# A change to a kernel

A Trainium2 kernel in raw Bass. Each change is traced through the code before it is run; then its result is given, and at the end why.

## The inputs

From the reference program:

~~~python
D_MODEL = 1024
BATCH = 1
SEQ = 256
DEPTH = 4
N_MIXERS = 3
N_A_LAYERS = (DEPTH + 2) // 3
N_B_LAYERS = (DEPTH + 1) // 3
N_C_LAYERS = DEPTH // 3
RMS_EPS = 1e-6
CONV_W = 3
NA_HEAD_DIM = 64
NA_HEADS = D_MODEL // NA_HEAD_DIM
GRID_W = 64
NA_MAX_ROWS = 8
NA_COLS = 16
NA_QCOLS = 16
NA_SPAN = NA_QCOLS + NA_COLS
HYENA_ORDER = 2
HYENA_BANDS = 16
HYENA_EMB = 1 + 2 * HYENA_BANDS
HYENA_FILTER_HIDDEN = 64
HYENA_DECAY_TARGET = 1e-2
HYENA_FAST_DECAY = 0.3
HYENA_SLOW_DECAY = 1.5
FFN_HIDDEN = ((8 * D_MODEL + 3 * 256 - 1) // (3 * 256)) * 256
DEPTH_2 = 1
N_META = 16
CHUNK = 128
META_PAD = (-N_META) % CHUNK
RET_HEADS = 8
RET_DK = 64
RET_DV = 128
RET_QK_W = RET_HEADS * RET_DK
RET_V_W = RET_HEADS * RET_DV
MLA_HEADS = 8
MLA_Q_RANK = 384
MLA_KV_RANK = 256
MLA_NOPE = 64
MLA_ROPE = 32
MLA_DV = 64
MLA_QK = MLA_NOPE + MLA_ROPE
D_FF = ((-(-8 * D_MODEL // 3) + 255) // 256) * 256
ROPE_BASE = 10000.0
GN_EPS = 1e-5
D_IN = int(sum(SPLIT_SIZES))
def setup_inputs(seed=0):
    out = dict(first_inputs(seed))
    for name, value in second_inputs(seed + 1).items():
        if name != "x":
            out[name + "_2"] = value
    return out
def setup_inputs(seed=0):
    import zlib
    import numpy as np
    out = dict(_drawn_inputs(seed))
    spreads = {}
    factors = {'b_q_norm_g': 8.0,
     'b_k_norm_g': 8.0,
     'b_rpb': 8.0,
     'c_short_b': 7.004,
     'c_f_b1': 8.0,
     'c_f_b2': 8.0,
     'c_f_freq': 8.0,
     'norm_mix_w_2': 8.0,
     'ret_gn_w_2': 8.0,
     'mla_q_norm_w_2': 8.0,
     'mla_kv_norm_w_2': 8.0,
     'norm_ffn_w_2': 7.53}
    for name, (base, spread) in spreads.items():
        noise = np.random.default_rng([zlib.crc32(name.encode()), seed]).standard_normal(out[name].shape)
        drawn = base * np.exp(spread * noise) if base else spread * noise
        out[name] = __import__('jax').numpy.asarray(drawn.astype(out[name].dtype))
    for name, factor in factors.items():
        out[name] = (out[name] * factor).astype(out[name].dtype)
    return out
~~~

## The kernel

This version passes the check below. Parts that the changes do not touch are left out, as marked.

~~~python
import math
from contextlib import ExitStack
import numpy as np
import concourse.bass as bass
from concourse import mybir
F32 = mybir.dt.float32
F32R = mybir.dt.float32r
ALU = mybir.AluOpType
ACT = mybir.ActivationFunctionType
AXX = mybir.AxisListType.X
P = 128
D = 1024
C = D // P
SEQ, META = 256, 16
L = SEQ + META
# ... lines 16 to 56 left out
class Phase:
    def __init__(self, name, panels, k, panel0, tile0, bank0, tiles, block0):
        self.name, self.n, self.k, self.p0, self.t0, self.b0 = name, panels, k, panel0, tile0, bank0
# ... lines 60 to 83 left out
HC = 512
# ... lines 85 to 100 left out
def build(nc, a, out):
# ... lines 102 to 116 left out
    hyx = overlay("hyx", [("ab", [P, 2, 2, HC], F32), ("ut", [P, 2, HC], F32)])
# ... lines 118 to 133 left out
    filt_hid = sb("filt_hid", [P, SEQ])
    bank = [ctx.enter_context(nc.psum_tensor(f"bank{i}", [P, 512], F32)) for i in range(8)]
    start = overlay("start", [("conv", [P, 40 * 256], F32), ("filt_in", [EMB, SEQ + P], F32),
                              ("filt_w2", [FHID, P], F32), ("filt_x", [P, SEQ], F32)])
    filt_in, filt_w2, filt_x = start["filt_in"], start["filt_w2"], start["filt_x"]
    ffn = overlay("ffn", [("hh", [P, FC, L], F32R), ("hl", [P, FC, L], F32R)])
    Y = [("yh", [P, C, L], F32R), ("yl", [P, C, L], F32R)]
    cm = overlay("conv", Y + [("c", [P, C, SEQ], F32), ("cv", [P, C, SEQ], F32), ("cu", [P, 2, SEQ + 2], F32)])
    at = overlay("att", Y + [("qkv", [P, 24, SEQ], F32), ("sq", [P, 4, SEQ], F32), ("km", [NH, SEQ], F32),
                             ("kt", [NH, SEQ], F32), ("kr", [NH, SEQ], F32), ("qm", [P, 2 * NH], F32),
                             ("qt", [P, 2 * NH], F32), ("qr", [P, 2 * NH], F32), ("gain", [P, 1], F32),
                             ("bias", [P, 8, 4, P], F32), ("tab", [P, NATAB], F32), ("s", [P, 3, 4, P], F32),
                             ("pt", [P, 2, 4, P], F32), ("vt", [P, 8, 4, P], F32), ("mx", [P, 3, 4], F32),
                             ("sm", [P, 3, 4], F32), ("rs", [P, 3, 4], F32)])
    hy = overlay("hy", Y + [("z", [P, 24, SEQ], F32), ("rawz", [P, 2, SEQ + 2], F32), ("t1", [P, HC], F32),
                            ("pad", [P, 2 * FC * L - 2 * C * L - 24 * SEQ - 2 * (SEQ + 2) - HC], F32),
                            ("H", [P, 2, 4, HC], F32), ("frY", [P, 4, HC], F32),
                            ("fdft", [P, 2, 2 * SEQ], F32), ("hdft", [P, 4 * P], F32), ("idft", [P, 4, SEQ], F32),
                            ("decay", [P, 2, HC], F32), ("w3", [P, 2, HC], F32), ("inv", [P, 2, HJ], F32)]) | hyx
    rt_parts = Y + [("t", [P, 24, L], F32), ("yc", [P, RH, SEQ], F32), ("var", [P, RH, SEQ], F32),
                    ("ge", [P, SEQ + RH * RW], F32), ("sd", [P, 2, 3, SEQ], F32)]
    rt = overlay("ret", rt_parts + [("vt", [P, 3, D], F32), ("tab", [P, NRTAB], F32)])
    rx = overlay("rel", rt_parts + [("rel", [P, 2, RW], F32), ("e2", [P, 2, RW], F32), ("lg", [P, 2, RH], F32),
                                    ("dec", [P, 2, RH], F32)])
    RETY = [("retyh", [P, C, L], F32R), ("retyl", [P, C, L], F32R)]
    ML0 = RETY + [("yh", [P, 4, L], F32R), ("yl", [P, 4, L], F32R)]
    gate_rows = rt["ge"][:, 0:16 * SEQ].rearrange("p (j n) -> p j n", j=16)
    latents = rt["t"][:, 8:14, :]
    keys_roped = rt["t"][:, 14:16, :]
    def decay_of(h):
        return rt["ge"][:, SEQ + RW * h:SEQ + RW * h + RW]
    def flat(t):
        return t[:].rearrange("p a b -> p (a b)")[:, 0:MH * MDV]
    mla_vt = [flat(silu), flat(square), flat(gate)]
    latent_sq = [silu[:, 0, :], silu[:, 1, :], square[:, 0, :], square[:, 1, :], gate[:, 0, :]]
    latent_rr = [sumsq, root]
    uv = [rt["t"][:, 4 * i:4 * i + 2, :].rearrange("p a b -> p (a b)")[:, 0:MH * MDV] for i in range(2)]
    ml = overlay("mla", ML0 + [("c", [P, 6, L], F32), ("kr", [P, 2, L], F32),
                               ("q", [P, 2, SEQ], F32), ("pad", [P, 8 * L - 2 * SEQ], F32),
                               ("res", [P, C, SEQ], F32), ("qraw", [P, SEQ], F32), ("k", [P, 2, L], F32),
                               ("mx", [P, 3, 2], F32), ("sm", [P, 3, 2], F32), ("rs", [P, 3, 2], F32),
                               ("pad2", [P, RH * SEQ - SEQ - 2 * L - 18], F32), ("g", [P, 16, SEQ], F32),
                               ("uq", [P, 3, MH * MQK], F32), ("uk", [P, 2, MH * NOPE], F32),
                               ("pad3", [P, SEQ + RH * RW + 6 * SEQ + 3 * D - 16 * SEQ - 3 * MH * MQK - 2 * MH * NOPE],
                                F32), ("tab", [P, NMTAB], F32)]) | mlx
    def filter_parts(n):
        if n == 1:
            return [hya["ab"][:, p] for p in range(2)]
        return [hy["ab"][:, p] if n else hy["H"][:, 1, 2 * p:2 * p + 2, :] for p in range(2)]
    def magnitudes(n):
        return hy["H"][:, n % 2, 0:2, :]
    def spectrum_bank(n, i):
        return bank[(0, 1, 2, 0)[i] + (0 if n >= 2 else 4)]
    hya = overlay("hya", [("ab", [P, 2, 2, HC], F32), ("ut", [P, 2, HC], F32)])
    def turned_values(u):
        return hy["ut"] if u else hya["ut"]
    def turn_bank(u, r):
        return bank[r + (2 if u else 4)]
    def back_bank(u, j):
        return bank[j + (4 if u == 3 else 0)]
    def sum_bank(n):
        return bank[3 if n >= 2 else 7]
    pair = gate[:].rearrange("p a b -> p (a b)")[:, 0:HC]
    mg = overlay("mrg", ML0 + [("yh2", [P, C, L], F32R), ("yl2", [P, C, L], F32R), ("r", [P, C, SEQ], F32)])
    def v(name, m=0):
        return vec[:, bass.ds(VEC[name] + m, 1)]
    def k_(name, n, rows=P):
        return con[0:rows, CON[name]:CON[name] + n]
    ident, ones = k_("ident", P), k_("ones", P)
    A = slice(META, L)
    B = slice(0, L)
    Q = slice(0, SEQ)
    def roped_cols(i):
        return A if i < 4 else B
    def latent_cols(g):
        return Q if g == 0 else B
    loaded = [sem(f"panel_loaded{i}") for i in range(RING)]
    start_loaded = sem("start_loaded")
    filt_loaded = sem("filt_loaded")
    panel_hi, panel_lo, panel_used = sem("panel_hi"), sem("panel_lo"), sem("panel_used")
    bank_free = sem("proj_bank_free")
    x_hi, x_lo = sem("x_hi"), sem("x_lo")
    norm_total, root_ready, rinv_ready = sem("norm_total"), sem("root_ready"), sem("rinv_ready")
    squared, sum_added = sem("squared"), sem("sum_added")
    gate_silu, hid_ready, hid_hi, hid_lo = sem("gate_silu"), sem("hid_ready"), sem("hid_hi"), sem("hid_lo")
    y_ready, y_hi, y_lo = sem("y_ready"), sem("y_hi"), sem("y_lo")
    dve_chain, act_chain, pool_chain = sem("dve_chain"), sem("act_chain"), sem("pool_chain")
    eps_set = sem("eps_set")
    filt_ps, filt_arg, filt_sin = sem("filt_ps"), sem("filt_arg"), sem("filt_sin")
    bias_loaded, bias_masked = sem("bias_loaded"), sem("bias_masked")
    na = {s: sem(f"na_{s}") for s in ("loaded", "squared", "sums", "k_root", "k_inv", "spread", "k_ready", "q_root",
                                      "q_ready", "vps", "vt", "scores", "biased", "exp", "p", "turned", "pt", "out")}
    hs = {s: sem(f"hy_{s}") for s in ("tables", "decay_in", "filter_in", "ws", "F", "ab", "abs", "am", "norm", "inv", "Hps", "even",
                                      "wings", "turned", "ut", "U", "Y", "back", "z")}
    re = {s: sem(f"ret_{s}") for s in ("loaded", "tab", "lg", "e", "E", "silu", "rot", "roped", "vps", "vt", "scores",
                                       "sd", "yps", "squared", "yc", "vps2", "var", "rr")}
# ... lines 230 to 255 left out
    def _(sp):
# ... lines 257 to 262 left out
        def panels(ph, first, n):
            src, width = (a["w8"], K8 * P) if ph.k == K8 else (a["w11"], K11 * P)
            def one(i, j):
                p = ph.p0 + first + j + 4 * i
                slot = (ph.p0 + first + j) % RING
                if ph.p0 + first >= RING:
                    sp.wait_ge(panel_lo, p - RING + 1)
                sp.dma_start(raw[:, slot, 0:width], src[ph.block0 + first + j + 4 * i]).then_inc(loaded[slot], 16)
            if n >= 8:
                with sp.Fori(0, n // 4) as i:
                    for j in range(4):
                        one(i, j)
                for j in range(n % 4):
                    one(n // 4, j)
            else:
                for j in range(n):
                    one(0, j)
        def filter_weights(n):
            half, order = n % 2, n // 2
            for r in range(2):
                sp.dma_start(hy["w3"][FHID * r:FHID * r + FHID, :, :],
                             a["filt_w3"][:, 2 * order:2 * order + 2, half * HC:(half + 1) * HC])\
                    .then_inc(hs["filter_in"], 16)
        def filter_decay(n):
            half = n % 2
            sp.dma_start(hy["decay"][:], a["decay"][:, :, half * HC:(half + 1) * HC]).then_inc(hs["decay_in"], 16)
        for name in ORDER:
            ph = PH[name]
            if name == "in0":
                panels(ph, 0, 4)
                panels(ph, 4, 20)
            elif name == "up0":
                panels(ph, 0, 8)
                sp.dma_start(at["tab"][:], a["att_tab"]).then_inc(na["loaded"], 16)
                for q in range(4):
                    panels(ph, 8 + 4 * q, 4)
                    sp.dma_start(at["bias"][:, 2 * q:2 * q + 2], a["bias"][:, 2 * q:2 * q + 2]).then_inc(bias_loaded, 16)
                panels(ph, 24, ph.n - 24)
            elif name == "up1":
                panels(ph, 0, 8)
                sp.wait_ge(y_lo, YBASE["in1"] + C)
                sp.dma_start(hy["hdft"][:], a["hdft"]).then_inc(hs["tables"], 16)
                panels(ph, 8, 4)
                filter_weights(0)
                panels(ph, 12, 4)
                filter_decay(0)
                panels(ph, 16, 4)
                sp.dma_start(hy["idft"][:], a["idft"]).then_inc(hs["tables"], 16)
                for r in range(2):
                    panels(ph, 20 + 4 * r, 4)
# ... lines 313 to 325 stand in the diff
            elif name == "out2":
                sp.wait_ge(hs["ab"], 4)
                filter_decay(2)
                panels(ph, 0, 4)
                sp.wait_ge(hs["ws"], 3)
                filter_weights(3)
                sp.wait_ge(hs["ab"], 6)
                filter_decay(3)
                panels(ph, 4, 4)
            elif name == f"down{DEPTH - 1}":
                sp.wait_ge(panel_used, PH[f"up{DEPTH - 1}"].p0)
                sp.dma_start(rx["rel"][:], a["ret_rel"]).then_inc(re["loaded"], 16)
                sp.dma_start(rx["dec"][:], a["decays"].broadcast_to([P, 2, RH])).then_inc(re["loaded"], 16)
                sp.dma_start(rt["tab"][:], a["ret_tab"]).then_inc(re["tab"], 16)
                panels(ph, 0, ph.n)
            elif name == "in_gate":
                panels(ph, 0, 4)
                sp.wait_ge(re["vps"], 8)
                sp.wait_ge(re["roped"], 8)
                sp.dma_start(ml["tab"][:], a["mla_tab"]).then_inc(ms["tab"], 16)
                panels(ph, 4, 4)
                panels(ph, 8, 3)
                sp.wait_ge(re["scores"], 2)
                for i in range(2):
                    sp.dma_start(uv[i], a["uv"][:, i, :]).then_inc(ms["uv"], 16)
                panels(ph, 11, 5)
                sp.wait_ge(re["yps"], RH)
                sp.wait_ge(re["sd"], RH)
                sp.dma_start(ml["uq"][:], a["uq"]).then_inc(ms["loaded"], 16)
                sp.dma_start(ml["uk"][:], a["uk"]).then_inc(ms["loaded"], 16)
            else:
                panels(ph, 0, ph.n)
        for m in range(C):
            sp.wait_ge(out_ready, m + 1)
            sp.dma_start(out[:, m, :], x[:, m, A]).then_inc(stored, 16)
        sp.wait_ge(stored, 16 * C)
    @block.tensor
    def _(pe):
        def panel(ph, i, j, hi, lo, cols, ready, place=None):
            slot = (ph.p0 + j) % RING
            pe.wait_ge(panel_lo, ph.p0 + j + 1 + 4 * i)
            if ph.name == "mla_out":
                groups = [(2 * j, range(4)), (2 * j + 1, range(4))]
            elif ph.k == K11:
                groups = [(j // 2, range(K11 * (j % 2), K11 * (j % 2) + K11))]
# ... lines 371 to 373 left out
            for tile, ks in groups:
# ... lines 375 to 377 left out
                elif ph.k == K11 and j % 2 == 0:
                    pe.wait_ge(bank_free, ph.t0 + tile + 3 + 2 * i)
                elif ph.k == K8:
# ... lines 381 to 511 left out
                mm.then_inc(na["out"], 1)
            def out_slices(k0, n):
                po = PH["out1"]
                if k0 == 0:
                    pe.wait_ge(bank_free, tiles_out(ph))
                    pe.wait_ge(panel_lo, po.p0 + 2)
                for k in range(k0, k0 + n):
                    pe.wait_ge(y_lo, YBASE["in1"] + k + 1)
                    for j in range(2):
                        slot = (po.p0 + j) % RING
                        ps = bank[(po.b0 + j) % 4][:, 0:SEQ]
                        wc = slice(k * P, (k + 1) * P)
                        pe.matmul(ps, whi[:, slot, wc], at["yh"][:, k, A], start=k == 0, stop=False)
                        pe.matmul(ps, whi[:, slot, wc], at["yl"][:, k, A], start=False, stop=False)
                        mm = pe.matmul(ps, wlo[:, slot, wc], at["yh"][:, k, A], start=False, stop=k == C - 1)
                        if k == C - 1:
                            mm.then_inc(panel_used, 1)
            first_panels(ph, xh, xl, A, (x_lo, C * norm), norm, A)
            pe.wait_ge(na["loaded"], 16)
            for m in range(2, 16):
                panel(ph, 0, m, xh, xl, A, None)
                if m >= 2:
                    head_sums(m - 2)
                for k in {12: range(4), 14: range(4, 6), 15: range(6, 8)}.get(m, ()):
                    spread(k)
            for t in range(12):
                if t < 8:
                    panel(ph, 0, 16 + t, xh, xl, A, None,
                          (ATT_V[t % 2], ph.t0 + 16 + t + (1 if t < 2 else 3)))
                if t == 0:
                    head_sums(14)
                    head_sums(15)
                if 1 <= t <= 8:
                    turn_values(t - 1)
                    scores(t - 1)
                if 3 <= t <= 10:
                    turn_weights(t - 3)
                if t >= 9:
                    out_slices(2 * t - 18, 2)
                if 4 <= t:
                    weigh_values(t - 4)
            out_slices(6, 2)
            for j in range(2, 8):
                panel(PH["out1"], j // 4, j % 4, at["yh"], at["yl"], A, None)
        def hyena(norm):
# ... lines 557 to 567 stand in the diff
                        rows = slice(FHID * part, FHID * part + FHID)
                        mm = pe.matmul(bank[4 + 2 * part + r][:], filt_hid[rows, r * P:(r + 1) * P], pair[rows, :],
                                       start=True, stop=True)
# ... lines 571 to 576 stand in the diff
                    for r in range(2):
                        mm = pe.matmul(sum_bank(n)[:, j:j + 1], magnitudes(n)[:, r, j * P:(j + 1) * P], ones[:, 0:1],
                                       start=r == 0, stop=r == 1)
                mm.then_inc(hs["norm"], 1)
            def filter_spectra(n, which=range(4)):
                for i in which:
                    if i == 3:
                        pe.wait_ge(hs["even"], 2 * n + 1)
                    pe.matmul(spectrum_bank(n, i)[:], hy["hdft"][:, i * P:(i + 1) * P],
# ... lines 586 to 593 stand in the diff
                    pe.wait_ge(hs["z"], HJ * (u - 1))
                for r in range(2):
                    for j in range(HJ):
                        mm = pe.transpose(turn_bank(u, r)[:, j * P:(j + 1) * P],
                                          hy["z"][:, HJ * (u % 2) + j, r * P:(r + 1) * P], ident)
                mm.then_inc(hs["turned"], 1)
            def out_slices(ks):
                po = PH["out2"]
                for k in ks:
                    pe.wait_ge(y_lo, YBASE["in2"] + k + 1)
                    for j in range(3):
                        if k == 0:
                            pe.wait_ge(panel_lo, po.p0 + j + 1)
                            pe.wait_ge(bank_free, po.t0 + j + 1)
                        slot = (po.p0 + j) % RING
                        ps = bank[(po.b0 + j) % 4][:, 0:SEQ]
                        wc = slice(k * P, (k + 1) * P)
                        pe.matmul(ps, whi[:, slot, wc], hy["yh"][:, k, A], start=k == 0, stop=False)
                        pe.matmul(ps, whi[:, slot, wc], hy["yl"][:, k, A], start=False, stop=False)
                        mm = pe.matmul(ps, wlo[:, slot, wc], hy["yh"][:, k, A], start=False, stop=k == C - 1)
                        if k == C - 1:
                            mm.then_inc(panel_used, 1)
            ph = PH["in2"]
            first_panels(ph, xh, xl, A, (x_lo, C * norm), norm, A)
            for j in range(2, 4):
                panel(ph, 0, j, xh, xl, A, None)
            def spectra(u):
                pe.wait_ge(hs["ut"], u + 1)
                if u in (1, 2):
                    pe.wait_ge(hs["ab"], 2 * u + 4)
                for i, f in enumerate((0, 2, 1, 3)):
                    for r in range(2):
                        mm = pe.matmul(bank[4 + f][:], hy["fdft"][:, r, f * P:(f + 1) * P], turned_values(u)[:, r, :],
                                       start=r == 0, stop=r == 1)
                    if i % 2:
                        mm.then_inc(hs["U"], 1)
            def back(u):
                pe.wait_ge(hs["Y"], 2 * u + 2)
                pe.wait_ge(hs["wings"], min(u + 2, 4))
                for j in range(HJ):
                    if j == 2 and u < 3:
                        pe.wait_ge(hs["ut"], u + 2)
                    for i in range(4):
                        mm = pe.matmul(back_bank(u, j)[:, 0:SEQ], hy["frY"][:, i, j * P:(j + 1) * P], hy["idft"][:, i, :],
                                       start=i == 0, stop=i == 3)
# ... lines 639 to 661 stand in the diff
            back(0)
            for u in range(1, 4):
                spectra(u)
                if u < 3:
                    filter_sums(u + 1)
                    filter_spectra(u + 1)
                if u < 2:
                    filters(u + 2)
                if u < 3:
                    turn(u + 1)
                else:
                    pe.wait_ge(hs["z"], HJ * u)
                    out_slices(range(0, HJ))
                back(u)
            out_slices(range(HJ, C))
            for j in range(3, 8):
                panel(PH["out2"], j // 4, j % 4, hy["yh"], hy["yl"], A, None)
        def retention_in(norm):
            ph = PH["in_ret"]
            first_panels(ph, xh, xl, A, (x_lo, C * norm), norm, B)
            for j in range(2, 4):
                panel(ph, 0, j, xh, xl, A, None)
            with pe.Fori(1, 4) as i:
                for j in range(4):
                    panel(ph, i, j, xh, xl, B, None)
            with pe.Fori(4, 6) as i:
                for j in range(4):
                    panel(ph, i, j, xh, xl, A, None)
        def retention():
            panel(PH["in_mla"], 0, 0, xh, xl, A, None)
            pe.wait_ge(bank_free, tiles_out(PH["in_ret"]))
            pe.wait_ge(re["tab"], 16)
            rot = rt["tab"][:, RTAB["rot"]:RTAB["rot"] + P]
            centre = rt["tab"][:, RTAB["center"]:RTAB["center"] + P]
            for i in range(8):
                if i >= 2:
                    pe.wait_ge(re["roped"], i - 1)
                cols = roped_cols(i)
                pe.matmul(bank[4 + i % 2][:, 0:cols.stop - cols.start], rot, rt["t"][:, i, cols], start=True,
                          stop=True).then_inc(re["rot"], 1)
                if i >= 2:
                    pe.wait_ge(re["vt"], i - 1)
                for r, (t0, tn) in enumerate(JT):
                    mm = pe.matmul(bank[6 + i % 2][0:tn, r * P:(r + 1) * P], rt["t"][:, 8 + i, t0:t0 + tn], centre,
                                   start=True, stop=True)
# ... lines 707 to 842 left out
        for layer, kind in enumerate(KINDS):
            if kind == "attention":
                attention(norm)
            elif kind == "hyena":
# ... lines 847 to 852 left out
            bufs = {"conv": cm, "attention": at, "hyena": hy}[kind]
# ... lines 854 to 871 left out
    def steps(eng, ph, first, n, step, chain=None, per=0, ahead=4, loop=True):
# ... lines 873 to 895 left out
    def _(act):
# ... lines 897 to 908 left out
        def only_split(ph, first=0, n=None):
# ... lines 910 to 928 left out
        def first_taps(ph, first, n):
            def step(i, j, k):
                m = j + 4 * i
                split_hi(ph, first, i, j, k)
                if ph.name == "in2":
                    act.wait_ge(bank_free, ph.t0 + j + 5 + 4 * i)
                    src, dst, bias = hy["rawz"][:, j % 2, 0:SEQ], hy["z"][:, m, :], v("c_bias", m)
# ... lines 936 to 975 left out
                    nc.scalar.activation(at["kt"][:], bank[4][0:NH, 0:SEQ], ACT.Sqrt,
                                         bias=eps[0:NH, 0:1]).then_inc(na["k_root"], 1)
            for t in range(11):
                if t == 1:
                    act.wait_ge(na["sums"], 16)
                    nc.scalar.activation(at["qt"][:], bank[5][:, 0:2 * NH], ACT.Sqrt,
                                         bias=eps[:, 0:1]).then_inc(na["q_root"], 1)
                if t < 8:
                    split_hi(ph, 16, 0, t, K8)
                c = t - 1
                if 0 <= c < 8:
                    act.wait_ge(na["vps"], c + 1)
                    nc.scalar.copy(at["vt"][:, c].rearrange("p a b -> p (a b)"), bank[7][:]).then_inc(na["vt"], 1)
                u = t - 1
                if 0 <= u < 8:
                    act.wait_ge(na["biased"], u + 1)
                    for i in range(4):
                        e = nc.scalar.activation(at["s"][:, u % 3, i, :], at["s"][:, u % 3, i, :], ACT.Exp,
                                                 bias=at["mx"][:, u % 3, i:i + 1], scale=-1.0,
                                                 accum_out=at["sm"][:, u % 3, i:i + 1])
                    e.then_inc(na["exp"], 1)
                u = t - 3
                if 0 <= u < 8:
                    act.wait_ge(na["turned"], u + 1)
                    if u >= 2:
                        act.wait_ge(na["out"], u - 1)
                    nc.scalar.copy(at["pt"][:, u % 2].rearrange("p a b -> p (a b)"), bank[6][:]).then_inc(na["pt"], 1)
        def hyena():
            def magnitudes_of(n):
                act.wait_ge(hs["ab"], 2 * n + 2)
                for part in range(2):
                    ab = nc.scalar.activation(hy["H"][:, n % 2, 2 * part:2 * part + 2, :], filter_parts(n)[part],
                                              ACT.Abs)
                ab.then_inc(hs["abs"], 1)
            def even_parts(n):
                act.wait_ge(hs["norm"], n + 1)
                for part in range(2):
                    act.wait_ge(hs["Hps"], 4 * n + 2 * part + 1)
                    nc.scalar.copy(hy["H"][:, n % 2, 2 * part + 1, :],
                                   spectrum_bank(n, 2 * part)[:]).then_inc(hs["even"], 1)
            def turned(u):
                act.wait_ge(hs["turned"], u + 1)
                nc.scalar.copy(turned_values(u)[:, 0, :], turn_bank(u, 0)[:])
                nc.scalar.copy(turned_values(u)[:, 1, :], turn_bank(u, 1)[:]).then_inc(hs["ut"], 1)
# ... lines 1020 to 1035 stand in the diff
                turned(u + 1)
                if u < 2:
                    magnitudes_of(u + 2)
        def decay(h):
            if h >= 2:
                act.wait_ge(re["E"], h - 1)
            nc.scalar.activation(decay_of(h), rx["rel"][:, 0, :], ACT.Exp, scale=rx["lg"][:, 0, h:h + 1])
            nc.scalar.activation(rx["e2"][:, h % 2, :], rx["rel"][:, 1, :], ACT.Exp,
                                 scale=rx["lg"][:, 1, h:h + 1]).then_inc(re["e"], 1)
        def retention_in():
            ph = PH["in_ret"]
            only_split(ph, 0, 4)
            act.wait_ge(re["loaded"], 32)
            nc.scalar.activation(rx["lg"][:], rx["dec"][:], ACT.Exp).then_inc(re["lg"], 1)
            only_split(ph, 4, 4)
            act.wait_ge(re["lg"], 2)
            for g in range(4):
                decay(2 * g)
                decay(2 * g + 1)
                only_split(ph, 8 + 4 * g, 4)
        def retention():
            act.wait_ge(bank_free, tiles_out(PH["in_ret"]))
            act.wait_ge(re["E"], RH)
            for i in range(8):
                act.wait_ge(re["vps"], i + 1)
                nc.scalar.copy(rt["vt"][:, 0:2, i * P:(i + 1) * P],
                               bank[6 + i % 2][:, 0:2 * P].rearrange("p (a b) -> p a b", a=2))
                nc.scalar.copy(rt["vt"][0:JT[2][1], 2, i * P:(i + 1) * P],
                               bank[6 + i % 2][0:JT[2][1], 2 * P:3 * P]).then_inc(re["vt"], 1)
                if i < 6:
                    split_hi(PH["in_mla"], 0, i // 4, i % 4, K8)
                if 2 <= i < 7:
                    c, cols = i - 2, latent_cols(0 if i - 2 < QR // P else 1)
                    act.wait_ge(bank_free, PH["in_mla"].t0 + c + 5)
                    nc.scalar.activation(latent_sq[c][:, cols], latents[:, c, A if c < QR // P else B],
                                         ACT.Square).then_inc(ms["squared"], 1)
            for g in range(2):
                act.wait_ge(ms["mean"], g + 1)
                nc.scalar.activation(latent_rr[g][:, latent_cols(g)], (mean_sq, newton)[g][:, latent_cols(g)],
                                     ACT.Ln).then_inc(ms["ln"], 1)
            act.wait_ge(ms["ln"], 2)
            for g in (1, 0):
                rr = latent_rr[g][:, latent_cols(g)]
                nc.scalar.activation(rr, rr, ACT.Exp, scale=-0.5).then_inc(ms["rr"], 1)
            for m in range(8):
# ... lines 1081 to 1163 left out
        for layer, kind in enumerate(KINDS):
# ... lines 1165 to 1175 left out
            elif kind == "attention":
# ... lines 1177 to 1220 left out
    def _(dve):
# ... lines 1222 to 1265 left out
        def scaled(ph, first, n, dst, keep=None):
# ... lines 1267 to 1424 left out
        def wing_weights(n):
            dve.wait_ge(hs["filter_in"], 32 * (n + 1))
            V.scalar_tensor_tensor(out=pair, in0=hy["w3"][:, 1, :], scalar=con[:, CON["sign"]:CON["sign"] + 1],
                                   in1=hy["w3"][:, 0, :], op0=ALU.mult, op1=ALU.add).then_inc(hs["ws"], 1)
        def hyena():
            ph = PH["in2"]
            link(V.memset(hy["rawz"][:], 0.0))
            def conv_step(i, j, k):
                m = j + 4 * i
                rz, z = hy["rawz"][:, j % 2], hy["z"][:, m, :]
# ... lines 1435 to 1440 left out
                    link(V.scalar_tensor_tensor(out=z, in0=rz[:, t:t + SEQ],
                                                scalar=vec[:, bass.ds(VEC["c_conv"] + t * 24 + m, 1)], in1=z,
                                                op0=ALU.mult, op1=ALU.add))
            def decayed(n):
                dve.wait_ge(hs["decay_in"], 16 * (n + 1))
                for r in range(2):
                    dve.wait_ge(hs["F"], 2 * n + r + 1)
                    for part in range(2):
                        e = V.tensor_tensor(filter_parts(n)[part][:, r, :], bank[4 + 2 * part + r][:],
                                            hy["decay"][:, r, :], ALU.mult)
                    e.then_inc(hs["ab"], 1)
            def filter_magnitudes(n):
                dve.wait_ge(hs["abs"], n + 1)
                H = hy["H"][:, n % 2]
                link(V.memset(H[0:1, 2, :], 0.0))
                V.tensor_tensor(magnitudes(n), H[:, 0:2, :], H[:, 2:4, :], ALU.max).then_inc(hs["am"], 1)
            def inverse_sum(n):
                dve.wait_ge(hs["norm"], n + 1)
                V.reciprocal(hy["inv"][:, n % 2, :], sum_bank(n)[:, 0:HJ]).then_inc(hs["inv"], 1)
            def wings(n):
                H = hy["H"][:, n % 2]
                dve.wait_ge(hs["even"], 2 * n + 1)
                dve.wait_ge(hs["Hps"], 4 * n + 2)
                V.tensor_tensor(H[:, 0, :], H[:, 1, :], spectrum_bank(n, 1)[:], ALU.add)
                V.tensor_tensor(H[:, 1, :], H[:, 1, :], spectrum_bank(n, 1)[:], ALU.subtract)
                dve.wait_ge(hs["even"], 2 * n + 2)
                dve.wait_ge(hs["Hps"], 4 * n + 4)
                V.tensor_tensor(H[:, 2, :], H[:, 3, :], spectrum_bank(n, 3)[:], ALU.add)
                V.tensor_tensor(H[:, 3, :], spectrum_bank(n, 3)[:], H[:, 3, :],
                                ALU.subtract).then_inc(hs["wings"], 1)
            def multiply(n, which=range(2)):
                H, Yv = hy["H"][:, n % 2], hy["frY"]
                dve.wait_ge(hs["wings"], n + 1)
                for f in which:
                    dve.wait_ge(hs["U"], 2 * n + f + 1)
                    ur, us = bank[4 + f][:], bank[6 + f][:]
                    hc, hsn = H[:, f, :], H[:, 2 + f, :]
                    V.tensor_tensor(Yv[:, f, :], ur, hc, ALU.mult)
                    link(V.tensor_tensor(hy["t1"][:], us, hsn, ALU.mult))
                    link(V.tensor_tensor(Yv[:, f, :], Yv[:, f, :], hy["t1"][:], ALU.subtract))
                    V.tensor_tensor(Yv[:, 2 + f, :], us, hc, ALU.mult)
                    link(V.tensor_tensor(hy["t1"][:], ur, hsn, ALU.mult))
                    V.tensor_tensor(Yv[:, 2 + f, :], Yv[:, 2 + f, :], hy["t1"][:], ALU.add).then_inc(hs["Y"], 1)
                    dve.wait_ge(hs["Y"], 2 * n + f + 1)
# ... lines 1485 to 1511 stand in the diff
                    multiply(n)
                if n in (1, 2):
                    inverse_sum(n + 1)
                    wings(n + 1)
                if n < 2:
                    decayed(n + 2)
                for j in range(HJ):
                    cc = half * HJ + j
                    t = up[:, j % 2, 0:SEQ]
                    z = hy["z"]
                    link(V.tensor_scalar(t, z[:, cc, :], v("c_skip", order * C + cc), None, ALU.mult))
                    dve.wait_ge(hs["inv"], n + 1)
                    dve.wait_ge(hs["back"], 4 * n + j + 1)
                    link(V.scalar_tensor_tensor(out=t, in0=back_bank(n, j)[:, 0:SEQ], scalar=hy["inv"][:, n % 2, j:j + 1],
                                                in1=t, op0=ALU.mult, op1=ALU.add))
                    dst = z[:, cc, :] if order == 0 else hid[:, j % 2, 0:SEQ]
                    V.tensor_tensor(dst, z[:, 8 * (order + 1) + cc, :], t, ALU.mult).then_inc(hs["z"], 1)
                    dve.wait_ge(hs["z"], 4 * n + j + 1)
                    if order:
                        y_from_bank(hy, cc, dst, A, YBASE["in2"])
                if n == 0:
                    wing_weights(3)
                if n < 2:
                    filter_magnitudes(n + 2)
        def retention():
            ph = PH["in_ret"]
            def decay_product(h):
                dve.wait_ge(re["e"], h + 1)
                V.tensor_tensor(decay_of(h), decay_of(h), rx["e2"][:, h % 2, :], ALU.mult).then_inc(re["E"], 1)
            dve_steps(ph, 0, 4, scaled(ph, 0, 4, lambda j, m: rt["t"][:, m, A]))
            dve.wait_ge(re["lg"], 1)
            V.tensor_scalar(rx["lg"][:], rx["lg"][:], -1.0, None, ALU.mult).then_inc(re["lg"], 1)
            dve_steps(ph, 4, 4, scaled(ph, 4, 4, lambda j, m: rt["t"][:, 4 + m, :]))
            for g in range(4):
                f = 8 + 4 * g
                dve_steps(ph, f, 4, scaled(ph, f, 4, lambda j, m, f=f: rt["t"][:, f + m, B if f < 16 else A]))
                decay_product(2 * g)
                decay_product(2 * g + 1)
            dve.wait_ge(re["tab"], 16)
            cos, sin = (rt["tab"][:, RTAB[s]:RTAB[s] + L] for s in ("cos", "sin"))
            ph_mla = PH["in_mla"]
            latent_tile = scaled(ph_mla, 0, 6, lambda j, m: latents[:, m, A if m < QR // P else B])
            for i in range(8):
                dve.wait_ge(re["rot"], i + 1)
# ... lines 1556 to 1697 left out
        for layer, kind in enumerate(KINDS):
            if kind == "hyena":
                wing_weights(0)
# ... lines 1701 to 1706 left out
            elif kind == "attention":
# ... lines 1708 to 1747 left out
def shape_constants():
# ... lines 1749 to 1766 left out
    def rope(rows, half, first):
        inv = (f(10000.0) ** (-np.arange(half, dtype=f) / f(half))).astype(f)
        ang = (np.arange(L, dtype=f)[:, None] * inv[None]).astype(f)
# ... lines 1770 to 1877 left out
~~~

## The check

Each version is built for the chip and then run in the instruction-level simulator with its race detector on. The run must end, and the outputs must be finite and agree with the reference within bounds. A version can fail by a data race, a semaphore race, a deadlock, NaN or inf, wrong values, a read of memory that it has not written, or a refusal by the build. The simulator fills memory that was never written with NaN and refuses most reads of bytes that still belong to an earlier tile.

## Change 1, to the kernel above

~~~diff
--- before.py
+++ after.py
@@ -313,13 +313,13 @@
                     sp.dma_start(hy["fdft"][:, r], a["fdft"][:, r]).then_inc(hs["tables"], 16)
                 panels(ph, 28, ph.n - 28)
             elif name == "in2":
-                panels(ph, 0, 8)
+                panels(ph, 0, 9)
                 sp.wait_ge(hs["ws"], 1)
                 filter_weights(1)
-                panels(ph, 8, 5)
+                panels(ph, 9, 1)
                 sp.wait_ge(hs["ab"], 2)
                 filter_decay(1)
-                panels(ph, 13, 5)
+                panels(ph, 10, 8)
                 sp.wait_ge(hs["ws"], 2)
                 filter_weights(2)
                 panels(ph, 18, 6)
@@ -557,11 +557,10 @@
             def filters(n):
                 pe.wait_ge(hs["ws"], n + 1)
                 if n == 1:
-                    pe.wait_ge(hs["Y"], 2)
+                    pe.wait_ge(hs["ab"], 2)
                 for r in range(2):
                     if n == 2:
-                        pe.wait_ge(hs["wings"], 2)
-                        pe.wait_ge(hs["inv"], 2)
+                        pe.wait_ge(hs["Y"], r + 1)
                     elif n == 3:
                         pe.wait_ge(hs["Y"], 2 * (n - 2) + r + 1)
                     for part in range(2):
@@ -571,6 +570,12 @@
                     mm.then_inc(hs["F"], 1)
             def filter_sums(n):
                 pe.wait_ge(hs["am"], n + 1)
+                if n < 2:
+                    pe.wait_ge(hs["ab"], 4)
+                    pe.wait_ge(hs["tables"], 64)
+                if n == 1:
+                    pe.wait_ge(hs["wings"], 1)
+                    pe.wait_ge(hs["inv"], 1)
                 if n >= 2:
                     pe.wait_ge(hs["z"], HJ * (n - 1))
                 for j in range(HJ):
@@ -586,8 +591,8 @@
                               filter_parts(n)[i // 2][:, i % 2, :], start=True, stop=True).then_inc(hs["Hps"], 1)
             def turn(u):
                 if u == 0:
-                    pe.wait_ge(hs["wings"], 1)
-                    pe.wait_ge(hs["inv"], 1)
+                    pe.wait_ge(hs["wings"], 2)
+                    pe.wait_ge(hs["inv"], 2)
                 if u >= 2:
                     pe.wait_ge(hs["even"], 2 * u + 2)
                     pe.wait_ge(hs["inv"], u + 1)
@@ -639,23 +644,15 @@
                     mm.then_inc(hs["back"], 1)
             for p in range(4, 24):
                 panel(ph, p // 4, p % 4, xh, xl, A, None)
-                if p == 4:
-                    filters(0)
-                elif p == 9:
-                    pe.wait_ge(hs["tables"], 64)
-                    filter_sums(0)
-                    filter_spectra(0, range(3))
-                elif p == 10:
-                    filter_spectra(0, range(3, 4))
-                elif p == 12:
+                if p in (4, 7):
+                    filters(p // 7)
+                elif p in (11, 14):
+                    filter_sums(p // 14)
+                    filter_spectra(p // 14)
+                elif p == 16:
                     turn(0)
-                elif p == 13:
+                elif p == 17:
                     spectra(0)
-                elif p == 17:
-                    filters(1)
-                elif p == 22:
-                    filter_sums(1)
-                    filter_spectra(1)
             pe.wait_ge(bank_free, tiles_out(ph))
             turn(1)
             filters(2)
@@ -1020,16 +1017,12 @@
             tap = first_taps(PH["in2"], 0, 4)
             for p in range(4, 24):
                 tap(p // 4, p % 4, K8)
-                if p == 5:
-                    magnitudes_of(0)
-                elif p == 10:
-                    even_parts(0)
-                elif p == 12:
+                if p in (5, 8):
+                    magnitudes_of(p // 8)
+                elif p in (11, 14):
+                    even_parts(p // 14)
+                elif p == 16:
                     turned(0)
-                elif p == 19:
-                    magnitudes_of(1)
-                elif p == 22:
-                    even_parts(1)
             for u in range(3):
                 if u:
                     even_parts(u + 1)
@@ -1485,27 +1478,21 @@
             dve_steps(ph, 0, 4, conv_step, link, 8)
             for p in range(4, 24):
                 conv_step(p // 4, p % 4, K8)
+                if p in (5, 8):
+                    decayed(p // 8)
                 if p == 5:
-                    decayed(0)
-                elif p == 6:
-                    filter_magnitudes(0)
-                elif p == 10:
-                    inverse_sum(0)
-                elif p == 11:
-                    wings(0)
                     wing_weights(1)
-                elif p == 14:
+                elif p in (7, 10):
+                    filter_magnitudes(p // 10)
+                elif p in (12, 15):
+                    inverse_sum(p // 15)
+                    wings(p // 15)
+                elif p == 16:
+                    wing_weights(2)
+                elif p == 18:
                     multiply(0, range(1))
-                elif p == 15:
+                elif p == 19:
                     multiply(0, range(1, 2))
-                elif p == 18:
-                    decayed(1)
-                elif p == 20:
-                    filter_magnitudes(1)
-                elif p == 21:
-                    wing_weights(2)
-            inverse_sum(1)
-            wings(1)
             for n in range(4):
                 half, order = n % 2, n // 2
                 if n:
~~~

### Trace

1. Hunks in order.
- SP, `in2`: panels are split 9/1/8/6 instead of 8/5/5/6, around `filter_weights(1)`, `filter_decay(1)` and `filter_weights(2)`.
- PE `filters`: n=1 waits `ab` 2 instead of `Y` 2; n=2 waits `Y` r+1 instead of `wings` 2 and `inv` 2. Banks 4-7.
- PE `filter_sums`: new waits on `ab` 4, `tables` 64, and for n=1 `wings` 1 and `inv` 1. Bank 7 for n<2.
- PE `turn(0)`: waits `wings` 2 and `inv` 2. Banks 4, 5.
- PE loop: filters at p=4, 7; sums and spectra at 11, 14; turn at 16; spectra(0) at 17.
- ACT loop: `magnitudes_of` at 5, 8; `even_parts` at 11, 14; `turned(0)` at 16.
- DVE loop: `decayed` at 5, 8; `wing_weights(1)` at 5; `filter_magnitudes` at 7, 10; `inverse_sum` and `wings` at 12, 15; `wing_weights(2)` at 16; `multiply(0)` at 18, 19.

2. SP hunk. `panels(ph, 0, 9)` takes the Fori branch with 2 trips (panels 0-7), then `one(2, 0)`, panel 8. The slot expression ignores 4*i, so the passing code implies a ring whose period divides 4. `panels(ph, 9, 1)` gives p0+9, and `panels(ph, 10, 8)` gives 10-17 in two trips. The total is 9+1+8+6 = 24. Does SP stall against `wing_weights(1)`? With a ring of 4, panel 8 waits `panel_lo` for panel 4, which precedes DVE's p=5 extra work. `ws` 1 is already met by `wing_weights(0)`. `filter_in` then reaches 64. Panel 9 needs panel 5, and `ab` 2 comes from `decayed(0)` at DVE p=5, issued just before `wing_weights(1)`. `decay_in` reaches 32 before `decayed(1)` at p=8. Panels up to 17 need panel 13 at most, so `filter_in` 96 is available by p=16. No cycle appears here.

3. The single buffer `pair`. `wing_weights(1)` overwrites it at DVE p=5; `filters(0)` read it. `decayed(0)` immediately before waits `F` 1 and 2, and those increments follow the matmuls. For `wing_weights(2)` at p=16, `decayed(1)` at p=8 waited `F` 4. `w3` is first reloaded only after `ws` 1 and next only after `ws` 2, and `decay` only after `ab` 2. These close.

4. Banks 4-7 for the filters. `filters(1)` at PE p=7 waits `ab` 2, and both r parts of `decayed(0)` carry that increment on the later of two reads, so the banks are drained. `filter_sums(0)` writes bank 7 and `filter_spectra(0)` banks 4, 5, 6, 4, after `ab` 4. The i=3 reuse of bank 4 waits `even` 1. `filter_sums(1)` at p=14 waits `inv` 1 (bank 7 read) and `wings` 1 (banks 4-6 read). `turn(0)` waits `wings` 2 and `inv` 2. `filters(2)` uses banks 4+r and 6+r, which `multiply(0)` with f=r reads; `Y` r+1 follows those reads. All bank reuse is ordered.

5. Cycles among engines. PE p=7 needs `ws` 2 and `ab` 2, both from DVE p=5. DVE p=8 needs `F` 4 from PE p=7. ACT p=8 needs `ab` 4 from DVE p=8. DVE p=10 needs `abs` 2 from ACT p=8. PE p=11 needs `am` 1 from DVE p=7. ACT p=11 needs `norm` 1 and `Hps` 1, 3 from PE p=11, and PE's i=3 needs `even` 1, whose ACT copy needs only `Hps` 1. DVE p=12 follows. The second round, 14/14/15, repeats this. PE 16, ACT 16, PE 17, DVE 18 are in forward order. No deadlock is found.

6. SBUF now. Where do the undecayed-to-decayed filters live between `decayed` and `filter_spectra`? For n=0, `filter_parts(0)` is `hy["H"][:, 1, 2 * p:2 * p + 2, :]`: all four rows of H slot 1. For n=1 it is `hya["ab"]`. `decayed(0)` writes H slot 1. `magnitudes_of(0)` writes H slot 0 from it, and `filter_spectra(0)` still needs H slot 1 as its moving operand, `filter_parts(n)[i // 2][:, i % 2, :]`.

7. Who next writes H slot 1? `magnitudes_of(1)` does: `nc.scalar.activation(hy["H"][:, n % 2, 2 * part:2 * part + 2, :], ...)` with n=1 writes rows 0:2 and 2:4 of slot 1, the whole of filter 0. Before the change it ran at ACT p=19, after `even_parts(0)` at ACT p=10 had waited `Hps` 3, with the last spectrum at PE p=10. Now it runs at ACT p=8 under `act.wait_ge(hs["ab"], 4)` only. `ab` 4 comes from `decayed(1)` at DVE p=8, which depends on `filters(1)` at PE p=7. None of that waits for `Hps`. `filter_spectra(0)` has moved to PE p=11.

8. Can the spectra read filter 0 first? The i=3 matmul waits `even` 1. That is incremented by `even_parts(0)` at ACT p=11, behind `magnitudes_of(1)` on the same ACT queue, which the Trainium skill (PSUM) describes as strict FIFO. So i=3 certainly comes after the overwrite. For i=0 to 2, PE `panel` at p=11 first waits `panel_lo` for panel 11. ACT's `tap` calls `split_hi` for panel 11 only after p=8. The lo part naturally follows the hi part, though its body is left out. On that reading every `filter_spectra(0)` read lands after ACT's write, in order.

9. A further write hits the same slot: `filter_magnitudes(1)` at DVE p=10 does a memset of `H[0:1, 2, :]` and a max into rows 0:2. Is it ordered with PE p=11? `am` 1 does not cover it, since that is the p=7 increment. It is ordered if the lo split of panel 11 sits in DVE's `conv_step`. Its unused-looking `k` argument, matching `split_hi`'s, suggests so, but lines 1435-1440 are left out. If the split were elsewhere, this pair would be a race.

10. What value results? The sum of magnitudes for n=0 reads `magnitudes(0)` in slot 0, which is intact, so `inv` for n=0 is that of filter 0. The spectrum for n=0 is instead the DFT of filter 1's combined magnitudes in rows 0:2 and absolute values in rows 2:4. `wings(0)` builds H slot 0 from it, and `multiply(0)` filters the first half of the channels with it. Everything is written and finite, so neither NaN nor unwritten memory is expected. The sign structure and filter are replaced, which is far beyond rounding.

11. Remaining reuse of slot 1: `even_parts(1)` writes rows 1 and 3 after `norm` 2 and `Hps` 5 and 7. Row 1 is read by `filter_sums(1)`, covered by `norm` 2. `hya["ab"]` is written earlier now, at DVE p=8, but the placement of `hya` is left out and cannot be judged. `tables` 64 is awaited before the DFT operands are read.

12. Weighing. Counts, banks and cycles hold. The certain fault is filter 0 in H slot 1 overwritten by `magnitudes_of(1)` before `filter_spectra(0)` reads it. The printed dependencies through `even` 1 and the panel splits order the write before the read, so finite wrong values are forecast. A race report on the same slot is the main alternative, resting on unseen split lines.

Verdict before the run: it gives wrong values (chance of passing: 4 in 100).

### Result

The version failed with a data race.

~~~text
RaceCondition: Single-core race (core 0)
READ(hy_H) without proper synchronization with prior op WRITE(hy_H) which is Activation instruction #451, but this READ is only synchronized with Activation instructions through #450.
Prior Instruction I-9525 : ACT Activation wait:S[hy_ab]>=4 out=[dt.float32@hy_H_set+2048:[[4096, 128], [1, 1024]]] in=[dt.float32@hya_ab_set:[[2048, 128], [1, 1024]], 0, 1, 0] func=ActivationFunctionType.Abs 
Current Instruction I-4136 :  PE Matmult out=[dt.float32@bank4_set:[[512, 128], [1, 512]]] in=[dt.float32@hy_H_set+2048:[[4096, 128], [1, 512]], dt.float32@hy_hdft_set:[[512, 128], [1, 128]]] start_tensor_calc=True stop_tensor_calc=True tile_size=(128, 128) tile_position=(0, 0)  update:S[hy_Hps]++1
~~~

## Trying a fix

Step 7 found this fault. Activation #451 is `magnitudes_of(1)`, part 0, whose input is `hya_ab`; I-4136 is spectrum 0 of `filter_spectra(0)`. Both touch `hy_H`+2048. PE is synchronized only through #450, so step 8's ordering fails. The write must follow all four filter-0 reads.

~~~diff
--- before.py
+++ after.py
@@ -1001,4 +1001,6 @@
             def magnitudes_of(n):
                 act.wait_ge(hs["ab"], 2 * n + 2)
+                if n == 1:
+                    act.wait_ge(hs["Hps"], 4)
                 for part in range(2):
                     ab = nc.scalar.activation(hy["H"][:, n % 2, 2 * part:2 * part + 2, :], filter_parts(n)[part],
@@ -1018,6 +1020,6 @@
             for p in range(4, 24):
                 tap(p // 4, p % 4, K8)
-                if p in (5, 8):
-                    magnitudes_of(p // 8)
+                if p in (5, 12):
+                    magnitudes_of(p // 12)
                 elif p in (11, 14):
                     even_parts(p // 14)
@@ -1483,6 +1485,6 @@
                 if p == 5:
                     wing_weights(1)
-                elif p in (7, 10):
-                    filter_magnitudes(p // 10)
+                elif p in (7, 13):
+                    filter_magnitudes(p // 13)
                 elif p in (12, 15):
                     inverse_sum(p // 15)
~~~

`Hps` 4 is the last spectrum of filter 0, so ACT cannot overwrite slot 1 early. Its `even` 1 comes from ACT p=11, before the moved p=12 call. DVE p=13 then feeds PE p=14 through `am` 2, which gives a forward chain. The main risks are a wait cycle through left-out panel splits and a second race, perhaps in the unseen placement of `hya`. Both look less likely than a pass. Chance of passing: 83 in 100.

The patched version passed the check.

The pass confirms that the spectra's reads now precede the overwrite. The patch cures the fault: `filter_magnitudes(1)` is ordered too, through `abs` 2 (not run on a chip). It gives up the early places of `magnitudes_of(1)` at ACT p=8 and `filter_magnitudes(1)` at DVE p=10. Running filter 0's sums, spectra and `even_parts(0)` sooner after `ab` 4 is another place, untried; the overwrite would still have to be ordered after the last spectrum (`Hps` 4), and `even_parts(0)` waits only for `Hps` 3. No hunk was tested alone.

## Why change 1 failed

The check fails a data race, and the Trainium skill (architecture overview) says that engines synchronise only through semaphores. Before the change `ab` 4 protected these lines: it followed `filters(1)` at PE p=17, queued behind the spectra of p=9 and p=10. Change 1 moved `filters(1)` ahead of them. A chip would be harmed: the i=3 matmul waits `even` 1, which ACT issues behind the overwrite, so it reads filter 1's data (not run).

The trace in hindsight. Steps 6 and 7 found the right slot, writer and readers. Step 8 went wrong: "On that reading every `filter_spectra(0)` read lands after ACT's write, in order." It assumed that ACT splits panel 11 in the step of the same number, after p=8. The printed `steps(eng, ph, first, n, step, chain=None, per=0, ahead=4, loop=True)` has an `ahead=4` that may mean that splits run ahead of the step; its body and that of `split_hi` are left out, so `panel_lo` for panel 11 proved nothing. The message contradicts the assumption: had that count followed an ACT instruction issued after the write, PE would have been synchronized beyond #450.

The explicit waits of `filter_sums(0)` were the thing to list: `am` 1, `ab` 4 and `tables` 64, none after the write. Only i=3 has a proved order, through `even` 1.

Step 10 inherits the error: what i=0 to 2 read was not fixed. Step 12 repeats the error where it says that the panel splits order the write before the read, and so ranked wrong values first. Step 9 makes the same assumption about a lo split in `conv_step`. PE cannot have been ordered after `filter_magnitudes(1)`, because that waits `abs` 2 and would have covered the write. In the patched version this second pair is ordered by the same wait, since `abs` 2 now follows `Hps` 4.

To carry over. When a change alters the order between a writer of a shared buffer and the readers of its old contents, name the semaphore, with any queue order it rests on, that puts each old read before the new write; an order inferred from step numbers on two engines does not count unless a wait carries it.
